# A change to a kernel

A Trainium2 kernel in Tile for eight cores. Each change is traced through the code before it is run; then its result is given, and at the end why.

## The inputs

From the reference program:

~~~python
D_MODEL = 1024
BATCH = 1
SEQ = 512
DEPTH = 1
PLE_DIM = 256
CONV_WIDTH = 1024
CONV_K = 3
N_HEADS = 4
QK_DIM = 1024
V_DIM = 2048
DK = QK_DIM // N_HEADS
DV = V_DIM // N_HEADS
CHUNK = 64
EPS = 1e-6
SPLIT_SIZES = (CONV_WIDTH, CONV_WIDTH, CONV_WIDTH, CONV_WIDTH,
               QK_DIM, QK_DIM, V_DIM, V_DIM, V_DIM, N_HEADS, N_HEADS,
               D_MODEL, D_MODEL)
N_IN = sum(SPLIT_SIZES)
SPLIT_POINTS = tuple(int(s) for s in np.cumsum(SPLIT_SIZES)[:-1])
kernel_name = "hybrid_shortconv_mlstm_gated_merge"
_drawn_inputs = setup_float32
def setup_float32(seed: int = 0) -> dict:
    key = jax.random.key(0)
    ks = jax.random.split(key, 16)
    nrm = jax.random.normal
    f32 = jnp.float32
    x = nrm(ks[0], (BATCH, SEQ, D_MODEL), f32)
    p = nrm(ks[1], (DEPTH, BATCH, SEQ, PLE_DIM), f32)
    g_mix = 1.0 + 0.02 * nrm(ks[2], (DEPTH, D_MODEL), f32)
    w_in = nrm(ks[3], (DEPTH, D_MODEL, N_IN), f32) * D_MODEL ** -0.5
    conv_w = nrm(ks[4], (DEPTH, CONV_K, CONV_WIDTH), f32) * CONV_K ** -0.5
    conv_b = 0.02 * nrm(ks[5], (DEPTH, CONV_WIDTH), f32)
    w_a_out = nrm(ks[6], (DEPTH, CONV_WIDTH, D_MODEL), f32) * CONV_WIDTH ** -0.5
    gb_noise = 0.1 * nrm(ks[7], (DEPTH, 2 * N_HEADS), f32)
    f_offset = jnp.concatenate([jnp.zeros((N_HEADS,), f32), jnp.linspace(3.0, 6.0, N_HEADS, dtype=f32)])
    b_gates = gb_noise + f_offset
    g_head = 1.0 + 0.02 * nrm(ks[8], (DEPTH, V_DIM), f32)
    w_b_out = nrm(ks[9], (DEPTH, V_DIM, D_MODEL), f32) * V_DIM ** -0.5
    w_o = nrm(ks[10], (DEPTH, D_MODEL, D_MODEL), f32) * D_MODEL ** -0.5
    g_ple = 1.0 + 0.02 * nrm(ks[11], (DEPTH, D_MODEL), f32)
    w_ple_gate = nrm(ks[12], (DEPTH, D_MODEL, D_MODEL), f32) * D_MODEL ** -0.5
    w_ple = nrm(ks[13], (DEPTH, PLE_DIM, D_MODEL), f32) * PLE_DIM ** -0.5
    g_final = 1.0 + 0.02 * nrm(ks[14], (D_MODEL,), f32)
    return {"x": x, "p": p, "g_mix": g_mix, "w_in": w_in, "conv_w": conv_w,
            "conv_b": conv_b, "w_a_out": w_a_out, "b_gates": b_gates,
            "g_head": g_head, "w_b_out": w_b_out, "w_o": w_o, "g_ple": g_ple,
            "w_ple_gate": w_ple_gate, "w_ple": w_ple, "g_final": g_final}
def setup_float32(seed=0):
    import zlib
    import numpy as np
    out = dict(_drawn_inputs(seed))
    spreads = {}
    factors = {'g_mix': 4.185,
     'conv_b': 44.696,
     'g_head': 64.0,
     'g_ple': 64.0,
     'g_final': 8.251,
     'p': 8.0,
     'w_ple_gate': 8.0,
     'w_ple': 8.0}
    for name, (base, spread) in spreads.items():
        noise = np.random.default_rng([zlib.crc32(name.encode()), seed]).standard_normal(out[name].shape)
        drawn = base * np.exp(spread * noise) if base else spread * noise
        out[name] = __import__('jax').numpy.asarray(drawn.astype(out[name].dtype))
    for name, factor in factors.items():
        out[name] = (out[name] * factor).astype(out[name].dtype)
    return out
def setup_inputs():
    return {k: jnp.asarray(v).astype(jnp.bfloat16) for k, v in setup_float32(0).items()}
~~~

## The kernel

This version passes the check below.

~~~python
import math
from contextlib import ExitStack
import concourse.bass as bass
from concourse import mybir
F32 = mybir.dt.float32
F16 = mybir.dt.float16
BF16 = mybir.dt.bfloat16
ACT = mybir.ActivationFunctionType
OP = mybir.AluOpType
AX = mybir.AxisListType
ALL = ("core_a", "core_b", "hbm")
S, D, KB, TB, TL = 512, 1024, 8, 4, 64
EPS = 1e-6
NF = 14
NWARM = 11
OFF = dict(xa=0, ba=1024, ca=2048, za=3072, q=4096, k=5120, v=6144, o=8192, zb=10240,
           gates=12288, ga=12296, gb=13320)
def input_shard_spec():
    return {
        "p": (None, None, ALL, None),
        "conv_w": (None, None, ALL),
        "conv_b": (None, ALL),
        "g_head": (None, ALL),
    }
def kernel(tc, ins, outs):
    nc = tc.nc
    pe, dve, act, pool, sp = nc.tensor, nc.vector, nc.scalar, nc.gpsimd, nc.sync
    ET = mybir.EngineType
    pid = nc.partition_id()
    hd = (pid >> 1).with_bounds(min_val=0, max_val=3)
    par = (pid & 1).with_bounds(min_val=0, max_val=1)
    out = outs[0]
    win = ins["w_in"][0].rearrange("(k p) n -> p k n", p=128)
    ALLC = [list(range(8))]
    def after(later, earlier):
        tc.add_manual_dep(later.ins, earlier.ins.name,
                          mybir.DependencyInfo(mybir.DependencyClass.Sync, mybir.DependencyReason.DATA),
                          reason="load order")
    with ExitStack() as st:
        cp = st.enter_context(tc.sbuf_pool(name="const", bufs=1))
        wp = st.enter_context(tc.sbuf_pool(name="wts", bufs=1))
        bp = st.enter_context(tc.sbuf_pool(name="big", bufs=1))
        kp = st.enter_context(tc.sbuf_pool(name="work", bufs=2))
        pp = st.enter_context(tc.psum_pool(name="psum", bufs=8))
        st.enter_context(tc.manual_schedule(engines={ET.PE, ET.SP, ET.DVE, ET.Activation}))
        w1 = ExitStack()
        w1p = w1.enter_context(tc.sbuf_pool(name="w1", bufs=1))
        def psum(shape=(128, 512), dt=F32):
            return pp.tile(list(shape), dt, name="ps", tag="ps")
        def ft(nm, shape=(128, S)):
            return kp.tile(list(shape), F32, name=nm, tag="f", bufs=NF)
        u_snd = bp.tile([128, 8, 2, TL], BF16, name="u_snd")
        u_rcv = bp.tile([128, 8, 2, TL], BF16, name="u_rcv")
        ya_snd = bp.tile([128, 8, TL], BF16, name="ya_snd")
        ya_rcv = bp.tile([128, 8, TL], BF16, name="ya_rcv")
        sg_snd = bp.tile([128, 8, 2, TL], BF16, name="sg_snd")
        sg_rcv = bp.tile([128, 8, 2, TL], BF16, name="sg_rcv")
        st_snd = bp.tile([128, TB], F32, name="st_snd")
        st_rcv = bp.tile([128, 8, TB], F32, name="st_rcv")
        o_snd = bp.tile([TL, D], BF16, name="o_snd")
        cst = ExitStack()
        cc = cst.enter_context(tc.collective(replica_groups=ALLC, sems=4,
                                            shared_outs=[u_rcv[:], ya_rcv[:], sg_rcv[:], st_rcv[:]]))
        xt = w1p.tile([128, TB, D], BF16, name="xt")
        for tb in range(TB):
            (sp if tb % 2 == 0 else act).dma_start(
                out=xt[:, tb, :], in_=ins["x"][0, tb * 128:(tb + 1) * 128, :])
        gmx = cp.tile([8, 128], BF16, name="gmx")
        act.dma_start(out=gmx[:], in_=ins["g_mix"][0].rearrange("(a b) -> a b", b=128))
        loads = []
        def chain(ins_, depth):
            if len(loads) >= depth:
                after(ins_, loads[-depth])
            loads.append(ins_)
        wv = w1p.tile([128, KB, 264], BF16, name="wv")
        sp.dma_start(out=wv[:, :, 0:256], in_=win[:, :, bass.ds(OFF["v"] + pid * 256, 256)])
        sp.dma_start(out=wv[:, :, 256:264], in_=win[:, :, OFF["gates"]:OFF["gates"] + 8])
        bgb = cp.tile([128, 8], BF16, name="bgb")
        sp.dma_start(out=bgb[:], in_=ins["b_gates"][0:1, :].to_broadcast([128, 8]))
        def load_w(nm, off, n):
            w = w1p.tile([128, KB, n], BF16, name="w_" + nm)
            chain(sp.dma_start(out=w[:], in_=win[:, :, bass.ds(off, n)]), 4)
            return w
        wk = load_w("k", OFF["k"] + hd * 256, 256)
        wq = load_w("q", OFF["q"] + hd * 256, 256)
        wo_ = load_w("o", OFF["o"] + pid * 256, 256)
        wzb = load_w("zb", OFF["zb"] + pid * 256, 256)
        vecs = cp.tile([128, 128], BF16, name="vecs")
        dve.memset(vecs[:], 0.0)
        sp.dma_start(out=vecs[0:8, :], in_=ins["g_ple"][0].rearrange("(a b) -> a b", b=128))
        sp.dma_start(out=vecs[8:11, :], in_=ins["conv_w"][0])
        sp.dma_start(out=vecs[11:12, :], in_=ins["conv_b"][:, :])
        sp.dma_start(out=vecs[12:14, :], in_=ins["g_head"][0].rearrange("(a b) -> a b", b=128))
        sp.dma_start(out=vecs[14:22, :], in_=ins["g_final"][:].rearrange("(a b) -> a b", b=128))
        GPLE, CW, CB, GH, GF = 0, 8, 11, 12, 14
        wcv = {n: load_w(n, OFF[n] + pid * 128, 128) for n in ("xa", "ca", "ba", "za")}
        wgg = load_w("gg", OFF["ga"] + par * 1024 + hd * 256, 256)
        pown = cp.tile([TL, 256], BF16, name="pown")
        sp.dma_start(out=pown[:], in_=ins["p"][0, 0])
        xown = bp.tile([128, D], BF16, name="xown")
        pool.memset(xown[TL:, :], 0.0)
        sp.dma_start(out=xown[0:TL, :], in_=ins["x"][0, bass.ds(pid * TL, TL), :])
        wple = wp.tile([128, 2, D], BF16, name="wple")
        chain(sp.dma_start(out=wple[:], in_=ins["w_ple"][0].rearrange("(k p) n -> p k n", p=128)), 3)
        def load_full(nm, src, kb):
            w = wp.tile([128, kb, D], BF16, name="f_" + nm)
            v = src.rearrange("(k p) n -> p k n", p=128)
            for i in range(kb):
                chain(sp.dma_start(out=w[:, i, :], in_=v[:, i, :]), 4)
            return w
        wb = load_full("wb", ins["w_b_out"][0], 16)
        wa = load_full("wa", ins["w_a_out"][0], 8)
        wo = load_full("wo", ins["w_o"][0], 8)
        wg = load_full("wg", ins["w_ple_gate"][0], 8)
        act.preload_act_table_set("natural_log_exp_and_others")
        warm = cp.tile([128, 512], BF16, name="warm")
        dve.memset(warm[:], 0.0)
        nhalf = cp.tile([128, 4], F32, name="nhalf")
        dve.memset(nhalf[:], -0.5)
        def ident(dt, nm):
            t = cp.tile([128, 128], dt, name=nm)
            dve.memset(t[:], 0.0)
            pool.affine_select(out=t[:], in_=t[:], compare_op=OP.not_equal, fill=1.0, base=0,
                               pattern=[[-1, 128]], channel_multiplier=1)
            return t
        idb = ident(BF16, "idb")
        id16 = ident(F16, "id16")
        id32 = ident(F32, "id32")
        mask = cp.tile([128, 128], F32, name="mask")
        dve.memset(mask[:], 0.0)
        pool.affine_select(out=mask[:], in_=mask[:], compare_op=OP.is_ge, fill=-1e30, base=0,
                           pattern=[[1, 128]], channel_multiplier=-1)
        ones32 = cp.tile([128, 512], F32, name="ones32")
        dve.memset(ones32[:], 1.0)
        onesb = cp.tile([128, 128], BF16, name="onesb")
        dve.memset(onesb[:], 1.0)
        d1 = kp.tile([128, TL], F32, name="d1", bufs=1)
        dve.memset(d1[:], 0.0)
        ups = kp.tile([128, S + 2], F32, name="ups", bufs=1)
        dve.memset(ups[:, 0:2], 0.0)
        wps = psum()
        def warmup(n):
            for i in range(n):
                pe.matmul(wps[:], lhsT=warm[:, 0:128], rhs=warm[:], start=True, stop=True)
        warmup(NWARM)
        gmp = psum((128, 8), BF16)
        pe.transpose(gmp[:], gmx[:], idb[0:8, 0:8])
        gmT = cp.tile([128, 8], F32, name="gmT")
        dve.tensor_copy(gmT[:], gmp[:])
        ss = kp.tile([128, TB], F32, name="ss", bufs=1)
        rr = kp.tile([128, TB], F32, name="rr", bufs=1)
        hT = bp.tile([128, KB, S], F16, name="hT")
        vsb = bp.tile([128, TB, 256], F16, name="vsb")
        gr = kp.tile([128, TB, 8], F32, name="gr", bufs=1)
        dgs = {}
        def sumsq(tb):
            junk = kp.tile([128, D], BF16, name="junk", tag="f", bufs=NF)
            act.activation(junk[:], xt[:, tb, :], ACT.Square, accum_out=ss[:, tb:tb + 1])
        def norm_r(tb):
            dve.tensor_scalar(rr[:, tb:tb + 1], ss[:, tb:tb + 1], 1.0 / D, EPS, op0=OP.mult, op1=OP.add)
            pool.tensor_tensor(rr[:, tb:tb + 1], rr[:, tb:tb + 1], nhalf[:, 0:1], op=OP.pow)
        def norm_d(tb):
            dgs[tb] = kp.tile([128, 128], F16, name="dg", bufs=4)
            dve.tensor_scalar(dgs[tb][:], id16[:], rr[:, tb:tb + 1], None, op0=OP.mult)
        def tr(tb, h):
            ps = psum((128, 4, 128))
            for k in range(4):
                kb = h * 4 + k
                pe.matmul(ps[:, k, :], lhsT=xt[:, tb, kb * 128:(kb + 1) * 128], rhs=dgs[tb][:],
                          start=True, stop=True)
            return ps
        def evac(tb, h, ps):
            if h == 0 or tb < 2:
                dve.tensor_tensor(hT[:, h * 4:h * 4 + 4, tb * 128:(tb + 1) * 128], ps[:],
                                  gmT[:, h * 4:h * 4 + 4].unsqueeze(2).to_broadcast([128, 4, 128]), op=OP.mult)
            else:
                for k in range(4):
                    act.activation(hT[:, h * 4 + k, tb * 128:(tb + 1) * 128], ps[:, k, :], ACT.Copy,
                                   scale=gmT[:, h * 4 + k:h * 4 + k + 1])
        def vproj(tb):
            ps = psum((128, 264))
            for kb in range(KB):
                pe.matmul(ps[:], lhsT=hT[:, kb, tb * 128:(tb + 1) * 128], rhs=wv[:, kb, :],
                          start=kb == 0, stop=kb == KB - 1)
            return ps
        def vevac(tb, ps):
            dve.tensor_tensor(gr[:, tb, :], ps[:, 256:264], bgb[:], op=OP.add)
            act.copy(vsb[:, tb, :], ps[:, 0:256])
        for tb in range(TB):
            sumsq(tb)
        norm_r(0)
        norm_d(0)
        t00, t01 = tr(0, 0), tr(0, 1)
        norm_r(1)
        evac(0, 0, t00)
        norm_d(1)
        t10, t11 = tr(1, 0), tr(1, 1)
        evac(0, 1, t01)
        norm_r(2)
        evac(1, 0, t10)
        norm_d(2)
        v0 = vproj(0)
        t20, t21 = tr(2, 0), tr(2, 1)
        evac(1, 1, t11)
        norm_r(3)
        evac(2, 0, t20)
        evac(2, 1, t21)
        norm_d(3)
        v1 = vproj(1)
        t30, t31 = tr(3, 0), tr(3, 1)
        vevac(0, v0)
        evac(3, 0, t30)
        evac(3, 1, t31)
        vevac(1, v1)
        vevac(2, vproj(2))
        vevac(3, vproj(3))
        def proj(w, j=0):
            ps = psum()
            for kb in range(KB):
                pe.matmul(ps[:], lhsT=w[:, kb, j * 128:(j + 1) * 128], rhs=hT[:, kb, :],
                          start=kb == 0, stop=kb == KB - 1)
            return ps
        il = kp.tile([128, 2, TB], F32, name="il", bufs=1)
        fr = kp.tile([128, TB], F32, name="fr", bufs=1)
        dve.tensor_copy(fr[:], gr[:, :, bass.ds(hd + 4, 1)].squeeze(2))
        dve.tensor_copy(il[:, 0, :], gr[:, :, bass.ds(hd, 1)].squeeze(2))
        fa = kp.tile([128, TB], F32, name="fa", bufs=1)
        act.activation(fa[:], fr[:], ACT.Abs)
        act.activation(fa[:], fa[:], ACT.Exp, scale=-1.0)
        act.activation(fa[:], fa[:], ACT.Ln, bias=1.0)
        dve.scalar_tensor_tensor(out=il[:, 1, :], in0=fr[:], scalar=0.0, in1=fa[:],
                                 op0=OP.min, op1=OP.subtract)
        qT = bp.tile([128, 2, S], F16, name="qT")
        kT = bp.tile([128, 2, S], F16, name="kT")
        act.copy(kT[:, 0, :], proj(wk, 0)[:])
        gps = [psum(), psum()]
        for gi in (1, 0):
            for tb in range(TB):
                pe.matmul(gps[gi][:, tb * 128:(tb + 1) * 128],
                          lhsT=il[:, gi, tb:tb + 1].to_broadcast([128, 128]), rhs=id32[:],
                          start=True, stop=True)
        Fc = ft("Fc")
        dve.tensor_tensor_scan(Fc[:], ones32[:], gps[1][:], 0.0, op0=OP.mult, op1=OP.add)
        g = ft("g")
        dve.tensor_tensor(g[:], gps[0][:], Fc[:], op=OP.subtract)
        M = ft("M")
        dve.tensor_tensor_scan(M[:], g[:], g[:], -3.0e38, op0=OP.max, op1=OP.max)
        act.copy(kT[:, 1, :], proj(wk, 1)[:])
        gc = kp.tile([128, TB], F32, name="gc", bufs=1)
        def diag_of(dst, src, j):
            jk = kp.tile([128, 128], F32, name="jk")
            dve.scalar_tensor_tensor(out=jk[:], in0=src[:, j * 128:(j + 1) * 128], scalar=1.0, in1=id32[:],
                                     op0=OP.mult, op1=OP.mult, accum_out=dst[:, j:j + 1])
        for j in range(TB):
            diag_of(gc, g, j)
        dve.tensor_scalar(gc[:], gc[:], -math.log(16.0), None, op0=OP.add)
        nM = ft("nM", (128, TB, 128))
        dve.tensor_tensor(nM[:], mask[:].unsqueeze(1).to_broadcast([128, TB, 128]),
                          M[:].rearrange("p (a b) -> p a b", b=128), op=OP.subtract)
        W = []
        for j in range(TB):
            w = ft("W%d" % j, (128, S - 128 * j))
            act.activation(w[:, 0:128], nM[:, j, :], ACT.Exp, bias=gc[:, j:j + 1])
            if j < TB - 1:
                act.activation(w[:, 128:], M[:, (j + 1) * 128:], ACT.Exp, bias=gc[:, j:j + 1], scale=-1.0)
            W.append(w)
        act.copy(qT[:, 0, :], proj(wq, 0)[:])
        dve.tensor_copy(qT[:, 1, :], proj(wq, 1)[:])
        P = []
        for j in range(TB):
            n = S - 128 * j
            sps = psum((128, n))
            for d in range(2):
                pe.matmul(sps[:], lhsT=kT[:, d, j * 128:(j + 1) * 128], rhs=qT[:, d, j * 128:],
                          start=d == 0, stop=d == 1)
            pj = kp.tile([128, n], BF16, name="P%d" % j, bufs=1)
            dve.tensor_tensor(pj[:], sps[:], W[j][:], op=OP.mult)
            P.append(pj)
        mm = ft("mm")
        dve.tensor_tensor(mm[:], Fc[:], M[:], op=OP.add)
        mc = kp.tile([128, TB], F32, name="mc", bufs=1)
        for j in range(TB):
            diag_of(mc, mm, j)
        em = kp.tile([128, TB], F32, name="em", bufs=1)
        act.activation(em[:], mc[:], ACT.Exp, scale=-1.0)
        vps = psum((128, 128), BF16)
        pe.transpose(vps[:], vecs[:], idb[:])
        vec = cp.tile([128, 24], F32, name="vec")
        dve.tensor_copy(vec[:], vps[:, 0:24])
        gh4 = cp.tile([128, 2], F32, name="gh4")
        dve.tensor_scalar(gh4[:], vec[:, GH:GH + 2], 0.25, None, op0=OP.mult)
        nps = [psum(), psum()]
        sqs = []
        for b in range(2):
            for j in range(TB):
                pe.matmul(nps[b][:, j * 128:], lhsT=vsb[:, j, b * 128:(b + 1) * 128], rhs=P[j][:],
                          start=j == 0, stop=j == TB - 1)
            sq = kp.tile([128, S], BF16, name="sq")
            act.activation(sq[:], nps[b][:], ACT.Square, scale=512.0 ** -0.5)
            sqs.append(sq)
        dps = psum((128, 2, TB))
        for tb in range(TB):
            for j in range(tb + 1):
                pe.matmul(dps[:, 0, tb:tb + 1], lhsT=P[j][:, (tb - j) * 128:(tb - j + 1) * 128], rhs=onesb[:, 0:1],
                          start=j == 0, stop=j == tb)
        da = kp.tile([128, TB], F32, name="da", bufs=1)
        act.activation(da[:], dps[:, 0, :], ACT.Abs)
        dve.tensor_tensor(da[:], da[:], em[:], op=OP.max)
        dm2 = kp.tile([128, TB], F32, name="dm2", bufs=1)
        dve.scalar_tensor_tensor(out=dm2[:], in0=da[:], scalar=0.5 * EPS, in1=da[:], op0=OP.mult, op1=OP.mult)
        to, tz, Bg = [None] * 2, [None] * 2, [None] * 2
        def gate_o(b):
            ps = proj(wo_, b)
            to[b] = ft("to")
            act.activation(to[b][:], ps[:], ACT.Tanh, scale=0.5)
        def gate_z(b):
            ps = proj(wzb, b)
            tz[b] = ft("tz")
            act.activation(tz[b][:], ps[:], ACT.Tanh, scale=0.5)
            A = ft("A")
            dve.scalar_tensor_tensor(out=A[:], in0=to[b][:], scalar=1.0, in1=ps[:], op0=OP.add, op1=OP.mult)
            dve.tensor_scalar(tz[b][:], tz[b][:], 1.0, gh4[:, b:b + 1], op0=OP.add, op1=OP.mult)
            Bg[b] = ft("Bt%d" % b)
            (pool if b == 0 else dve).tensor_tensor(Bg[b][:], A[:], tz[b][:], op=OP.mult)
        gate_o(0)
        qps = psum((128, TB))
        for tb in range(TB):
            for b in range(2):
                pe.matmul(qps[:, tb:tb + 1], lhsT=sqs[b][:, tb * 128:(tb + 1) * 128], rhs=onesb[:, 0:1],
                          start=b == 0, stop=b == 1)
        dve.tensor_tensor(st_snd[:], qps[:], dm2[:], op=OP.add)
        inc = cc.remote_dma_broadcast_einops(st_rcv[:], st_snd[:], remote_sem=cc.sems[0], repeat="R p c -> S p R c")
        cc.wait_inc(cc.sems[0], inc, acquire=[st_rcv[:]])
        gate_z(0)
        gate_o(1)
        rh = kp.tile([128, TB], F32, name="rh", bufs=1)
        h2 = (hd * 2).with_bounds(min_val=0, max_val=6)
        h3 = (hd * 2 + 1).with_bounds(min_val=1, max_val=7)
        dve.tensor_tensor(rh[:], st_rcv[:, bass.ds(h2, 1), :].squeeze(1), st_rcv[:, bass.ds(h3, 1), :].squeeze(1),
                          op=OP.add)
        pool.tensor_tensor(rh[:], rh[:], nhalf[:], op=OP.pow)
        rps = psum()
        for tb in range(TB):
            d32 = kp.tile([128, 128], F32, name="d32", bufs=4)
            dve.tensor_scalar(d32[:], id32[:], rh[:, tb:tb + 1], None, op0=OP.mult)
            pe.matmul(rps[:, tb * 128:(tb + 1) * 128], lhsT=ones32[:, 0:128], rhs=d32[:], start=True, stop=True)
        gate_z(1)
        rhb = ft("rhb")
        act.copy(rhb[:], rps[:])
        for b in range(2):
            nr = ft("nr")
            dve.tensor_tensor(nr[:], nps[b][:], rhb[:], op=OP.mult)
            dve.tensor_tensor(u_snd[:, :, b, :], nr[:].rearrange("p (s t) -> p s t", t=TL),
                              Bg[b][:].rearrange("p (s t) -> p s t", t=TL), op=OP.mult)
        inc = cc.remote_dma_broadcast_einops(u_rcv[:], u_snd[:], remote_sem=cc.sems[1],
                                             rearrange="R p S b t -> S p R b t")
        cc.wait_inc(cc.sems[1], inc, acquire=[u_rcv[:]])
        ps = proj(wcv["xa"])
        xa = ft("xa")
        act.copy(xa[:], ps[:])
        ps = proj(wcv["ca"])
        dve.tensor_tensor(ups[:, 2:], ps[:], xa[:], op=OP.mult)
        yc = ft("yc")
        pool.tensor_scalar(yc[:], ups[:, 0:S], vec[:, CW:CW + 1], vec[:, CB:CB + 1], op0=OP.mult, op1=OP.add)
        for j in (1, 2):
            dve.scalar_tensor_tensor(out=yc[:], in0=ups[:, j:j + S], scalar=vec[:, CW + j:CW + j + 1],
                                     in1=yc[:], op0=OP.mult, op1=OP.add)
        ps = proj(wcv["za"])
        tza = ft("tza")
        act.activation(tza[:], ps[:], ACT.Tanh, scale=0.5)
        dve.scalar_tensor_tensor(out=tza[:], in0=tza[:], scalar=1.0, in1=ps[:], op0=OP.add, op1=OP.mult)
        dve.scalar_tensor_tensor(out=tza[:], in0=tza[:], scalar=0.5, in1=yc[:], op0=OP.mult, op1=OP.mult)
        ps = proj(wcv["ba"])
        dve.tensor_tensor(ya_snd[:].rearrange("p s t -> p (s t)"), tza[:], ps[:], op=OP.mult)
        inc = cc.remote_dma_broadcast_einops(ya_rcv[:], ya_snd[:], remote_sem=cc.sems[2],
                                             rearrange="R p S t -> S p R t")
        cc.wait_inc(cc.sems[2], inc, acquire=[ya_rcv[:]])
        for j in range(2):
            ps = proj(wgg, j)
            tg = ft("tg")
            act.activation(tg[:], ps[:], ACT.Tanh, scale=0.5)
            dve.tensor_scalar(sg_snd[:, :, j, :], tg[:].rearrange("p (s t) -> p s t", t=TL), 0.5, 0.5,
                              op0=OP.mult, op1=OP.add)
        inc = cc.remote_dma_broadcast_einops(sg_rcv[:], sg_snd[:], remote_sem=cc.sems[3],
                                             rearrange="R p S j t -> S p R j t")
        cc.wait_inc(cc.sems[3], inc, acquire=[sg_rcv[:]])
        sgv = sg_rcv[:].rearrange("p (h g) j t -> p g h j t", g=2)
        dgf = cp.tile([128, KB, 128], BF16, name="dgf")
        for m in range(KB):
            dve.tensor_scalar(dgf[:, m, :], idb[:], vec[:, GF + m:GF + m + 1], None, op0=OP.mult)
        cst.close()
        w1.close()
        op_ = st.enter_context(tc.sbuf_pool(name="o", bufs=1, reuse_waits="tile"))
        o_rcv = op_.tile([TL, 8, D], BF16, name="o_rcv")
        c2 = st.enter_context(tc.collective(replica_groups=ALLC, sems=1, shared_outs=[o_rcv[:]]))
        H = 4
        def halves():
            return [psum((128, H, TL)) for _ in range(2)]
        ptp = psum((128, 2, TL), BF16)
        for j in range(2):
            pe.transpose(ptp[:, j, :], pown[:, j * 128:(j + 1) * 128], idb[0:TL, 0:TL])
        pT = kp.tile([128, 2, TL], BF16, name="pT", bufs=1)
        dve.tensor_copy(pT[:], ptp[:])
        x1p = halves()
        for m in range(KB):
            pe.matmul(x1p[m // H][:, m % H, :], lhsT=xown[:, m * 128:(m + 1) * 128], rhs=idb[:, 0:TL],
                      start=m % H == 0, stop=False, skip_group_check=True)
        plp = psum((128, KB, TL))
        for m in range(KB):
            for j in range(2):
                pe.matmul(plp[:, m, :], lhsT=wple[:, j, m * 128:(m + 1) * 128], rhs=pT[:, j, :],
                          start=j == 0, stop=j == 1)
        plh = ft("plh", (128, KB, TL))
        act.activation(plh[:], plp[:], ACT.Copy, scale=0.5)
        ybp = halves()
        for m in range(KB):
            for r in range(8):
                for b in range(2):
                    pe.matmul(ybp[m // H][:, m % H, :], lhsT=wb[:, r * 2 + b, m * 128:(m + 1) * 128],
                              rhs=u_rcv[:, r, b, :], start=r == 0 and b == 0, stop=r == 7 and b == 1)
        yap = halves()
        def mul_g(nm, src, gate, h):
            t = ft(nm, (128, H, TL))
            dve.tensor_tensor(t[:].rearrange("p (a j) t -> p a j t", j=2),
                              src[h][:].rearrange("p (a j) t -> p a j t", j=2),
                              sgv[:, gate, 2 * h:2 * h + 2], op=OP.mult)
            return t
        mg = [kp.tile([128, H, TL], BF16, name="mg%d" % h, bufs=1) for h in range(2)]
        m2 = [mul_g("m2%d" % h, ybp, 1, h) for h in range(2)]
        for m in range(KB):
            h = m // H
            for r in range(8):
                pe.matmul(yap[h][:, m % H, :], lhsT=wa[:, r, m * 128:(m + 1) * 128], rhs=ya_rcv[:, r, :],
                          start=r == 0, stop=r == 7)
            if m % H == H - 1:
                m1 = mul_g("m1%d" % h, yap, 0, h)
                dve.tensor_tensor(mg[h][:], m1[:], m2[h][:], op=OP.add)
        for h in range(2):
            for m in range(KB):
                for r in range(H):
                    pe.matmul(x1p[m // H][:, m % H, :], lhsT=wo[:, h * H + r, m * 128:(m + 1) * 128],
                              rhs=mg[h][:, r, :], start=False, stop=h == 1 and r == H - 1, skip_group_check=True)
        xg = [kp.tile([128, H, TL], BF16, name="xg%d" % h, bufs=1) for h in range(2)]
        sq1 = [kp.tile([128, H, TL], BF16, name="sq1%d" % h, bufs=1) for h in range(2)]
        xpl = [ft("xpl%d" % h, (128, H, TL)) for h in range(2)]
        zp = [psum((128, 2, TL)) for _ in range(4)]
        r1c = psum((TL, 1))
        r1b = psum((128, TL))
        r1 = kp.tile([TL, 1], F32, name="r1", bufs=1)
        r1s = kp.tile([128, TL], F32, name="r1s", bufs=1)
        def scale_x(h):
            dve.tensor_tensor(xg[h][:], x1p[h][:], vec[:, GPLE + h * H:GPLE + (h + 1) * H].unsqueeze(2)
                              .to_broadcast([128, H, TL]), op=OP.mult)
            act.activation(sq1[h][:], x1p[h][:], ACT.Square)
        def zmm(m, h):
            for r in range(H):
                pe.matmul(zp[m // 2][:, m % 2, :], lhsT=wg[:, h * H + r, m * 128:(m + 1) * 128],
                          rhs=xg[h][:, r, :], start=h == 0 and m % 2 == 0 and r == 0,
                          stop=h == 1 and r == H - 1, skip_group_check=True)
        scale_x(0)
        scale_x(1)
        for m in range(KB):
            zmm(m, 0)
        for m in range(KB):
            pe.matmul(r1c[:], lhsT=sq1[m // H][:, m % H, :], rhs=onesb[:, 0:1], start=m == 0, stop=m == KB - 1)
        dve.tensor_scalar(r1[:], r1c[:], 1.0 / D, EPS, op0=OP.mult, op1=OP.add)
        pool.tensor_tensor(r1[:], r1[:], nhalf[0:TL, 0:1], op=OP.pow)
        for h in (0, 1):
            dve.tensor_tensor(xpl[h][:], x1p[h][:], plh[:, h * H:(h + 1) * H, :], op=OP.add)
        dve.tensor_scalar(d1[0:TL, :], id32[0:TL, 0:TL], r1[:], None, op0=OP.mult)
        for m in range(KB):
            if m == 6:
                pe.matmul(r1b[:], lhsT=ones32[:, 0:128], rhs=d1[:], start=True, stop=True)
            zmm(m, 1)
        act.copy(r1s[:], r1b[:])
        zr = [kp.tile([128, 2, TL], F32, name="zr", bufs=4) for _ in range(4)]
        x2s = [kp.tile([128, 2, TL], BF16, name="x2", bufs=4) for _ in range(4)]
        sq2s = [kp.tile([128, 2, TL], BF16, name="sq2", bufs=4) for _ in range(4)]
        def z_a(i):
            dve.tensor_tensor(zr[i][:], zp[i][:], r1s[:].unsqueeze(1).to_broadcast([128, 2, TL]), op=OP.mult)
            act.activation(zr[i][:], zr[i][:], ACT.Tanh, scale=0.5)
        def z_b(i):
            dve.tensor_tensor(zr[i][:], zr[i][:], plh[:, 2 * i:2 * i + 2, :], op=OP.mult)
            dve.tensor_tensor(x2s[i][:], zr[i][:], xpl[i // 2][:, (i % 2) * 2:(i % 2) * 2 + 2, :], op=OP.add)
        def z_c(i):
            act.activation(sq2s[i][:], x2s[i][:], ACT.Square)
        z_a(0)
        z_a(1)
        z_b(0)
        z_a(2)
        z_c(0)
        z_b(1)
        z_a(3)
        z_c(1)
        z_b(2)
        z_c(2)
        z_b(3)
        z_c(3)
        otp = [psum((TL, 512)) for _ in range(2)]
        r2c = psum((TL, 1))
        for i in range(4):
            for j in range(2):
                m = 2 * i + j
                pe.matmul(otp[m // 4][:, (m % 4) * 128:(m % 4 + 1) * 128], lhsT=x2s[i][:, j, :], rhs=dgf[:, m, :],
                          start=True, stop=True)
            for j in range(2):
                pe.matmul(r2c[:], lhsT=sq2s[i][:, j, :], rhs=onesb[:, 0:1], start=i == 0 and j == 0,
                          stop=i == 3 and j == 1)
        r2 = kp.tile([TL, 1], F32, name="r2", bufs=1)
        dve.tensor_scalar(r2[:], r2c[:], 1.0 / D, EPS, op0=OP.mult, op1=OP.add)
        pool.tensor_tensor(r2[:], r2[:], nhalf[0:TL, 0:1], op=OP.pow)
        dve.tensor_scalar(o_snd[:, 0:512], otp[0][:], r2[:], None, op0=OP.mult)
        act.activation(o_snd[:, 512:], otp[1][:], ACT.Copy, scale=r2[:])
        inc = c2.remote_dma_broadcast_einops(o_rcv[:], o_snd[:], remote_sem=c2.sems[0], repeat="R p f -> S p R f")
        c2.wait_inc(c2.sems[0], inc, acquire=[o_rcv[:]])
        sp.dma_start(out=out[0].rearrange("(r p) f -> p r f", p=TL), in_=o_rcv[:])
~~~

## The check

Each version is built for the chip and then run in the instruction-level simulator with its race detector on. The run must end, and the outputs must be finite and agree with the reference within bounds. A version can fail by a data race, a semaphore race, a deadlock, NaN or inf, wrong values, a read of memory that it has not written, or a refusal by the build. The simulator fills memory that was never written with NaN and refuses most reads of bytes that still belong to an earlier tile. Tile gives a tile its slot at its first write; tiles of one tag take their slots in the order in which the code first writes them, while other ready work may be reordered; a deadlock over slots is found when the kernel is built. The race detector takes semaphore waits and drains, with what follows from them, as order. Queue order serves between TensorE's matmuls and transposes, except in the row-tile case below; on another engine it does not order a compute instruction's write after an earlier compute instruction's read, whatever the distance. It also counts as data races, when nothing orders them, two engines on one PSUM bank and 32-partition quadrant, reads included; two matmuls from different row tiles of one tiling mode into one bank and quadrant; and two Pool instructions in which different Q7 cores both read or both write the same 16 partitions, the cores being counted from each operand's start partition. A wait on an engine's compute instruction covers its earlier compute instructions. Most reads of SBUF or PSUM bytes last written under another tensor's name are refused, padding included.

## Change 1, to the kernel above

~~~diff
--- before.py
+++ after.py
@@ -2,6 +2,7 @@
 from contextlib import ExitStack
 import concourse.bass as bass
 from concourse import mybir
+from concourse.libnrt import PhysicalAddress, get_dma_mask_from_physical, logical_to_physical_core_id
 F32 = mybir.dt.float32
 F16 = mybir.dt.float16
 BF16 = mybir.dt.bfloat16
@@ -15,6 +16,12 @@
 NWARM = 11
 OFF = dict(xa=0, ba=1024, ca=2048, za=3072, q=4096, k=5120, v=6144, o=8192, zb=10240,
            gates=12288, ga=12296, gb=13320)
+def peer(arm, r):
+    phys = logical_to_physical_core_id(arm.logical - arm.logical % 8 + r, arm.node_id_4, trn_type="TRN2")
+    return PhysicalAddress.from_phys(phys), get_dma_mask_from_physical(int(arm) % 128, phys)
+def send(cc, sem, arm, r, dst, src):
+    pa, mask = peer(arm, r)
+    cc.remote_dma(dst, src, remote_sem=sem, pid=pa.pnc, routing_id=pa.rid, dma_engine_mask=mask)
 def input_shard_spec():
     return {
         "p": (None, None, ALL, None),
@@ -58,9 +65,10 @@
         st_snd = bp.tile([128, TB], F32, name="st_snd")
         st_rcv = bp.tile([128, 8, TB], F32, name="st_rcv")
         o_snd = bp.tile([TL, D], BF16, name="o_snd")
+        qk = bp.tile([128, 2, 2, S], F16, name="qk")
         cst = ExitStack()
-        cc = cst.enter_context(tc.collective(replica_groups=ALLC, sems=4,
-                                            shared_outs=[u_rcv[:], ya_rcv[:], sg_rcv[:], st_rcv[:]]))
+        cc = cst.enter_context(tc.collective(replica_groups=ALLC, sems=5,
+                                            shared_outs=[qk[:], u_rcv[:], ya_rcv[:], sg_rcv[:], st_rcv[:]]))
         xt = w1p.tile([128, TB, D], BF16, name="xt")
         for tb in range(TB):
             (sp if tb % 2 == 0 else act).dma_start(
@@ -81,8 +89,7 @@
             w = w1p.tile([128, KB, n], BF16, name="w_" + nm)
             chain(sp.dma_start(out=w[:], in_=win[:, :, bass.ds(off, n)]), 4)
             return w
-        wk = load_w("k", OFF["k"] + hd * 256, 256)
-        wq = load_w("q", OFF["q"] + hd * 256, 256)
+        wqk = load_w("qk", OFF["q"] + par * 1024 + hd * 256, 256)
         wo_ = load_w("o", OFF["o"] + pid * 256, 256)
         wzb = load_w("zb", OFF["zb"] + pid * 256, 256)
         vecs = cp.tile([128, 128], BF16, name="vecs")
@@ -130,6 +137,10 @@
         dve.memset(mask[:], 0.0)
         pool.affine_select(out=mask[:], in_=mask[:], compare_op=OP.is_ge, fill=-1e30, base=0,
                            pattern=[[1, 128]], channel_multiplier=-1)
+        tri = cp.tile([128, 128], F32, name="tri")
+        dve.memset(tri[:], 1.0)
+        pool.affine_select(out=tri[:], in_=tri[:], compare_op=OP.is_ge, fill=0.0, base=0,
+                           pattern=[[1, 128]], channel_multiplier=-1)
         ones32 = cp.tile([128, 512], F32, name="ones32")
         dve.memset(ones32[:], 1.0)
         onesb = cp.tile([128, 128], BF16, name="onesb")
@@ -142,11 +153,11 @@
         def warmup(n):
             for i in range(n):
                 pe.matmul(wps[:], lhsT=warm[:, 0:128], rhs=warm[:], start=True, stop=True)
-        warmup(NWARM)
+        warmup(9)
         gmp = psum((128, 8), BF16)
         pe.transpose(gmp[:], gmx[:], idb[0:8, 0:8])
         gmT = cp.tile([128, 8], F32, name="gmT")
-        dve.tensor_copy(gmT[:], gmp[:])
+        warmup(2)
         ss = kp.tile([128, TB], F32, name="ss", bufs=1)
         rr = kp.tile([128, TB], F32, name="rr", bufs=1)
         hT = bp.tile([128, KB, S], F16, name="hT")
@@ -190,27 +201,30 @@
             sumsq(tb)
         norm_r(0)
         norm_d(0)
+        dve.tensor_copy(gmT[:], gmp[:])
         t00, t01 = tr(0, 0), tr(0, 1)
+        for i in range(4):
+            pe.matmul(wps[:, 0:256], lhsT=warm[:, 0:128], rhs=warm[:, 0:256], start=True, stop=True)
         norm_r(1)
         evac(0, 0, t00)
         norm_d(1)
         t10, t11 = tr(1, 0), tr(1, 1)
+        norm_r(2)
         evac(0, 1, t01)
-        norm_r(2)
-        evac(1, 0, t10)
         norm_d(2)
         v0 = vproj(0)
         t20, t21 = tr(2, 0), tr(2, 1)
+        evac(1, 0, t10)
+        norm_r(3)
         evac(1, 1, t11)
-        norm_r(3)
+        norm_d(3)
+        t30, t31 = tr(3, 0), tr(3, 1)
+        v1 = vproj(1)
         evac(2, 0, t20)
         evac(2, 1, t21)
-        norm_d(3)
-        v1 = vproj(1)
-        t30, t31 = tr(3, 0), tr(3, 1)
-        vevac(0, v0)
         evac(3, 0, t30)
         evac(3, 1, t31)
+        vevac(0, v0)
         vevac(1, v1)
         vevac(2, vproj(2))
         vevac(3, vproj(3))
@@ -230,33 +244,41 @@
         act.activation(fa[:], fa[:], ACT.Ln, bias=1.0)
         dve.scalar_tensor_tensor(out=il[:, 1, :], in0=fr[:], scalar=0.0, in1=fa[:],
                                  op0=OP.min, op1=OP.subtract)
-        qT = bp.tile([128, 2, S], F16, name="qT")
-        kT = bp.tile([128, 2, S], F16, name="kT")
-        act.copy(kT[:, 0, :], proj(wk, 0)[:])
+        def qkproj(j):
+            (act.copy if j == 0 else dve.tensor_copy)(qk[:, bass.ds(par, 1), j, :].squeeze(1), proj(wqk, j)[:])
+        qkproj(0)
+        fps = psum((128, TB))
+        for tb in range(TB):
+            pe.matmul(fps[:, tb:tb + 1], lhsT=tri[:], rhs=il[:, 1, tb:tb + 1], start=True, stop=tb == 0)
+            for j in range(tb):
+                pe.matmul(fps[:, tb:tb + 1], lhsT=ones32[:, 0:128], rhs=il[:, 1, j:j + 1], start=False,
+                          stop=j == tb - 1)
         gps = [psum(), psum()]
         for gi in (1, 0):
             for tb in range(TB):
                 pe.matmul(gps[gi][:, tb * 128:(tb + 1) * 128],
                           lhsT=il[:, gi, tb:tb + 1].to_broadcast([128, 128]), rhs=id32[:],
                           start=True, stop=True)
+        Fcol = kp.tile([128, TB], F32, name="Fcol", bufs=1)
+        dve.tensor_copy(Fcol[:], fps[:])
+        gc = kp.tile([128, TB], F32, name="gc", bufs=1)
+        dve.scalar_tensor_tensor(out=gc[:], in0=il[:, 0, :], scalar=-math.log(16.0), in1=Fcol[:],
+                                 op0=OP.add, op1=OP.subtract)
         Fc = ft("Fc")
         dve.tensor_tensor_scan(Fc[:], ones32[:], gps[1][:], 0.0, op0=OP.mult, op1=OP.add)
         g = ft("g")
         dve.tensor_tensor(g[:], gps[0][:], Fc[:], op=OP.subtract)
         M = ft("M")
         dve.tensor_tensor_scan(M[:], g[:], g[:], -3.0e38, op0=OP.max, op1=OP.max)
-        act.copy(kT[:, 1, :], proj(wk, 1)[:])
-        gc = kp.tile([128, TB], F32, name="gc", bufs=1)
-        def diag_of(dst, src, j):
-            jk = kp.tile([128, 128], F32, name="jk")
-            dve.scalar_tensor_tensor(out=jk[:], in0=src[:, j * 128:(j + 1) * 128], scalar=1.0, in1=id32[:],
-                                     op0=OP.mult, op1=OP.mult, accum_out=dst[:, j:j + 1])
-        for j in range(TB):
-            diag_of(gc, g, j)
-        dve.tensor_scalar(gc[:], gc[:], -math.log(16.0), None, op0=OP.add)
         nM = ft("nM", (128, TB, 128))
         dve.tensor_tensor(nM[:], mask[:].unsqueeze(1).to_broadcast([128, TB, 128]),
                           M[:].rearrange("p (a b) -> p a b", b=128), op=OP.subtract)
+        qkproj(1)
+        for arm in tc.SwitchCoreId([ET.Pool], n=128):
+            me = arm.logical % 8
+            send(cc, cc.sems[4], arm, me ^ 1, qk[:, me & 1], qk[:, me & 1])
+            cc.wait_inc(cc.sems[4], bin(peer(arm, me ^ 1)[1]).count("1"), acquire=[qk[:]])
+        qT, kT = qk[:, 0], qk[:, 1]
         W = []
         for j in range(TB):
             w = ft("W%d" % j, (128, S - 128 * j))
@@ -264,8 +286,36 @@
             if j < TB - 1:
                 act.activation(w[:, 128:], M[:, (j + 1) * 128:], ACT.Exp, bias=gc[:, j:j + 1], scale=-1.0)
             W.append(w)
-        act.copy(qT[:, 0, :], proj(wq, 0)[:])
-        dve.tensor_copy(qT[:, 1, :], proj(wq, 1)[:])
+        Mcol = kp.tile([128, TB], F32, name="Mcol", bufs=1)
+        for j in range(TB):
+            jk = kp.tile([128, 128], F32, name="jk")
+            dve.scalar_tensor_tensor(out=jk[:], in0=M[:, j * 128:(j + 1) * 128], scalar=1.0, in1=id32[:],
+                                     op0=OP.mult, op1=OP.mult, accum_out=Mcol[:, j:j + 1])
+        dve.tensor_tensor(Mcol[:], Mcol[:], Fcol[:], op=OP.add)
+        em = kp.tile([128, TB], F32, name="em", bufs=1)
+        act.activation(em[:], Mcol[:], ACT.Exp, scale=-1.0)
+        vps = psum((128, 128), BF16)
+        pe.transpose(vps[:], vecs[:], idb[:])
+        vec = cp.tile([128, 24], F32, name="vec")
+        dve.tensor_copy(vec[:], vps[:, 0:24])
+        gh4 = cp.tile([128, 2], F32, name="gh4")
+        dve.tensor_scalar(gh4[:], vec[:, GH:GH + 2], 0.25, None, op0=OP.mult)
+        to, tz, Bg = [None] * 2, [None] * 2, [None] * 2
+        def gate_o(b):
+            ps = proj(wo_, b)
+            to[b] = ft("to")
+            act.activation(to[b][:], ps[:], ACT.Tanh, scale=0.5)
+        def gate_z(b):
+            ps = pz if b else proj(wzb, b)
+            tz[b] = ft("tz")
+            act.activation(tz[b][:], ps[:], ACT.Tanh, scale=0.5)
+            A = ft("A")
+            dve.scalar_tensor_tensor(out=A[:], in0=to[b][:], scalar=1.0, in1=ps[:], op0=OP.add, op1=OP.mult)
+            dve.tensor_scalar(tz[b][:], tz[b][:], 1.0, gh4[:, b:b + 1], op0=OP.add, op1=OP.mult)
+            Bg[b] = ft("Bt%d" % b)
+            pool.tensor_tensor(Bg[b][:], A[:], tz[b][:], op=OP.mult)
+        gate_o(0)
+        gate_z(0)
         P = []
         for j in range(TB):
             n = S - 128 * j
@@ -276,19 +326,7 @@
             pj = kp.tile([128, n], BF16, name="P%d" % j, bufs=1)
             dve.tensor_tensor(pj[:], sps[:], W[j][:], op=OP.mult)
             P.append(pj)
-        mm = ft("mm")
-        dve.tensor_tensor(mm[:], Fc[:], M[:], op=OP.add)
-        mc = kp.tile([128, TB], F32, name="mc", bufs=1)
-        for j in range(TB):
-            diag_of(mc, mm, j)
-        em = kp.tile([128, TB], F32, name="em", bufs=1)
-        act.activation(em[:], mc[:], ACT.Exp, scale=-1.0)
-        vps = psum((128, 128), BF16)
-        pe.transpose(vps[:], vecs[:], idb[:])
-        vec = cp.tile([128, 24], F32, name="vec")
-        dve.tensor_copy(vec[:], vps[:, 0:24])
-        gh4 = cp.tile([128, 2], F32, name="gh4")
-        dve.tensor_scalar(gh4[:], vec[:, GH:GH + 2], 0.25, None, op0=OP.mult)
+        gate_o(1)
         nps = [psum(), psum()]
         sqs = []
         for b in range(2):
@@ -308,21 +346,7 @@
         dve.tensor_tensor(da[:], da[:], em[:], op=OP.max)
         dm2 = kp.tile([128, TB], F32, name="dm2", bufs=1)
         dve.scalar_tensor_tensor(out=dm2[:], in0=da[:], scalar=0.5 * EPS, in1=da[:], op0=OP.mult, op1=OP.mult)
-        to, tz, Bg = [None] * 2, [None] * 2, [None] * 2
-        def gate_o(b):
-            ps = proj(wo_, b)
-            to[b] = ft("to")
-            act.activation(to[b][:], ps[:], ACT.Tanh, scale=0.5)
-        def gate_z(b):
-            ps = proj(wzb, b)
-            tz[b] = ft("tz")
-            act.activation(tz[b][:], ps[:], ACT.Tanh, scale=0.5)
-            A = ft("A")
-            dve.scalar_tensor_tensor(out=A[:], in0=to[b][:], scalar=1.0, in1=ps[:], op0=OP.add, op1=OP.mult)
-            dve.tensor_scalar(tz[b][:], tz[b][:], 1.0, gh4[:, b:b + 1], op0=OP.add, op1=OP.mult)
-            Bg[b] = ft("Bt%d" % b)
-            (pool if b == 0 else dve).tensor_tensor(Bg[b][:], A[:], tz[b][:], op=OP.mult)
-        gate_o(0)
+        pz = proj(wzb, 1)
         qps = psum((128, TB))
         for tb in range(TB):
             for b in range(2):
@@ -331,20 +355,27 @@
         dve.tensor_tensor(st_snd[:], qps[:], dm2[:], op=OP.add)
         inc = cc.remote_dma_broadcast_einops(st_rcv[:], st_snd[:], remote_sem=cc.sems[0], repeat="R p c -> S p R c")
         cc.wait_inc(cc.sems[0], inc, acquire=[st_rcv[:]])
-        gate_z(0)
-        gate_o(1)
+        gate_z(1)
+        ps = proj(wcv["xa"])
+        xa = ft("xa")
+        act.copy(xa[:], ps[:])
+        ps = proj(wcv["ca"])
         rh = kp.tile([128, TB], F32, name="rh", bufs=1)
         h2 = (hd * 2).with_bounds(min_val=0, max_val=6)
         h3 = (hd * 2 + 1).with_bounds(min_val=1, max_val=7)
         dve.tensor_tensor(rh[:], st_rcv[:, bass.ds(h2, 1), :].squeeze(1), st_rcv[:, bass.ds(h3, 1), :].squeeze(1),
                           op=OP.add)
         pool.tensor_tensor(rh[:], rh[:], nhalf[:], op=OP.pow)
+        dve.tensor_tensor(ups[:, 2:], ps[:], xa[:], op=OP.mult)
+        yc = ft("yc")
+        dve.tensor_scalar(yc[:], ups[:, 0:S], vec[:, CW:CW + 1], vec[:, CB:CB + 1], op0=OP.mult, op1=OP.add)
+        d32 = [kp.tile([128, 128], F32, name="d32", bufs=4) for _ in range(TB)]
+        for tb in range(TB):
+            dve.tensor_scalar(d32[tb][:], id32[:], rh[:, tb:tb + 1], None, op0=OP.mult)
+        ps = proj(wcv["za"])
         rps = psum()
         for tb in range(TB):
-            d32 = kp.tile([128, 128], F32, name="d32", bufs=4)
-            dve.tensor_scalar(d32[:], id32[:], rh[:, tb:tb + 1], None, op0=OP.mult)
-            pe.matmul(rps[:, tb * 128:(tb + 1) * 128], lhsT=ones32[:, 0:128], rhs=d32[:], start=True, stop=True)
-        gate_z(1)
+            pe.matmul(rps[:, tb * 128:(tb + 1) * 128], lhsT=ones32[:, 0:128], rhs=d32[tb][:], start=True, stop=True)
         rhb = ft("rhb")
         act.copy(rhb[:], rps[:])
         for b in range(2):
@@ -355,26 +386,26 @@
         inc = cc.remote_dma_broadcast_einops(u_rcv[:], u_snd[:], remote_sem=cc.sems[1],
                                              rearrange="R p S b t -> S p R b t")
         cc.wait_inc(cc.sems[1], inc, acquire=[u_rcv[:]])
-        ps = proj(wcv["xa"])
-        xa = ft("xa")
-        act.copy(xa[:], ps[:])
-        ps = proj(wcv["ca"])
-        dve.tensor_tensor(ups[:, 2:], ps[:], xa[:], op=OP.mult)
-        yc = ft("yc")
-        pool.tensor_scalar(yc[:], ups[:, 0:S], vec[:, CW:CW + 1], vec[:, CB:CB + 1], op0=OP.mult, op1=OP.add)
+        tza = ft("tza")
+        act.activation(tza[:], ps[:], ACT.Tanh, scale=0.5)
+        dve.scalar_tensor_tensor(out=tza[:], in0=tza[:], scalar=1.0, in1=ps[:], op0=OP.add, op1=OP.mult)
         for j in (1, 2):
             dve.scalar_tensor_tensor(out=yc[:], in0=ups[:, j:j + S], scalar=vec[:, CW + j:CW + j + 1],
                                      in1=yc[:], op0=OP.mult, op1=OP.add)
-        ps = proj(wcv["za"])
-        tza = ft("tza")
-        act.activation(tza[:], ps[:], ACT.Tanh, scale=0.5)
-        dve.scalar_tensor_tensor(out=tza[:], in0=tza[:], scalar=1.0, in1=ps[:], op0=OP.add, op1=OP.mult)
         dve.scalar_tensor_tensor(out=tza[:], in0=tza[:], scalar=0.5, in1=yc[:], op0=OP.mult, op1=OP.mult)
         ps = proj(wcv["ba"])
         dve.tensor_tensor(ya_snd[:].rearrange("p s t -> p (s t)"), tza[:], ps[:], op=OP.mult)
         inc = cc.remote_dma_broadcast_einops(ya_rcv[:], ya_snd[:], remote_sem=cc.sems[2],
                                              rearrange="R p S t -> S p R t")
         cc.wait_inc(cc.sems[2], inc, acquire=[ya_rcv[:]])
+        ptp = psum((128, 2, TL), BF16)
+        for j in range(2):
+            pe.transpose(ptp[:, j, :], pown[:, j * 128:(j + 1) * 128], idb[0:TL, 0:TL])
+        pT = kp.tile([128, 2, TL], BF16, name="pT", bufs=1)
+        dve.tensor_copy(pT[:], ptp[:])
+        dgf = cp.tile([128, KB, 128], BF16, name="dgf")
+        for m in range(KB):
+            dve.tensor_scalar(dgf[:, m, :], idb[:], vec[:, GF + m:GF + m + 1], None, op0=OP.mult)
         for j in range(2):
             ps = proj(wgg, j)
             tg = ft("tg")
@@ -385,9 +416,6 @@
                                              rearrange="R p S j t -> S p R j t")
         cc.wait_inc(cc.sems[3], inc, acquire=[sg_rcv[:]])
         sgv = sg_rcv[:].rearrange("p (h g) j t -> p g h j t", g=2)
-        dgf = cp.tile([128, KB, 128], BF16, name="dgf")
-        for m in range(KB):
-            dve.tensor_scalar(dgf[:, m, :], idb[:], vec[:, GF + m:GF + m + 1], None, op0=OP.mult)
         cst.close()
         w1.close()
         op_ = st.enter_context(tc.sbuf_pool(name="o", bufs=1, reuse_waits="tile"))
@@ -396,11 +424,6 @@
         H = 4
         def halves():
             return [psum((128, H, TL)) for _ in range(2)]
-        ptp = psum((128, 2, TL), BF16)
-        for j in range(2):
-            pe.transpose(ptp[:, j, :], pown[:, j * 128:(j + 1) * 128], idb[0:TL, 0:TL])
-        pT = kp.tile([128, 2, TL], BF16, name="pT", bufs=1)
-        dve.tensor_copy(pT[:], ptp[:])
         x1p = halves()
         for m in range(KB):
             pe.matmul(x1p[m // H][:, m % H, :], lhsT=xown[:, m * 128:(m + 1) * 128], rhs=idb[:, 0:TL],
@@ -511,6 +534,14 @@
         pool.tensor_tensor(r2[:], r2[:], nhalf[0:TL, 0:1], op=OP.pow)
         dve.tensor_scalar(o_snd[:, 0:512], otp[0][:], r2[:], None, op0=OP.mult)
         act.activation(o_snd[:, 512:], otp[1][:], ACT.Copy, scale=r2[:])
-        inc = c2.remote_dma_broadcast_einops(o_rcv[:], o_snd[:], remote_sem=c2.sems[0], repeat="R p f -> S p R f")
-        c2.wait_inc(c2.sems[0], inc, acquire=[o_rcv[:]])
+        for arm in tc.SwitchCoreId([ET.Pool], n=128):
+            me = arm.logical % 8
+            send(c2, c2.sems[0], arm, 0, o_rcv[:, me], o_snd[:])
+            if me == 0:
+                n = 0
+                for r in range(8):
+                    n += bin(get_dma_mask_from_physical(
+                        logical_to_physical_core_id(arm.logical + r, arm.node_id_4, trn_type="TRN2"),
+                        int(arm) % 128)).count("1")
+                c2.wait_inc(c2.sems[0], n, acquire=[o_rcv[:]])
         sp.dma_start(out=out[0].rearrange("(r p) f -> p r f", p=TL), in_=o_rcv[:])
~~~

### Trace

1. Hunks in diff order.
- Import and `peer`/`send`: helpers for one-to-one remote DMA.
- `qk` [128,2,2,512] F16, 4096 bytes per partition, replaces `qT`+`kT` (2 × 2048). The first collective gets `sems=5` and `qk[:]` in `shared_outs`.
- `wqk`, one 256-column load, replaces `wk` and `wq`.
- `tri` constant, 512 bytes.
- Warmup is split 9+2, `gmT` copy moves after `norm_d(0)`, four more matmuls write `wps`.
- Norm, transpose and evacuation order is reshuffled (tag `ps`).
- `qkproj`, `fps`, `Fcol` and the new `gc`; `diag_of` is removed.
- Pool switch sends and waits on `cc.sems[4]`.
- `Mcol`, `em`, `vec` and gates move up; `pz` is held.
- `rh`, conv and `d32` reorder; `ptp` and `pT` move before `cst.close()`, and `dgf`, already before it, moves further up.
- The final broadcast becomes a gather to rank 0 on `c2.sems[0]`.

2. PSUM slots at the front, eight in tag `ps`. `tr(3)` needs `norm_d(3)`, which follows `evac(1,1)` on DVE, and that needs only t11, issued earlier. `vproj(1)` reads hT of tb=1, evacuated before `norm_d(3)`. There is no cycle.

3. Is `gmT` read before it is written? `dve.tensor_copy(gmT[:], gmp[:])` precedes `evac(0, 0, t00)` in the code, so its writer is registered first.

4. Does `fps` sum correctly? `tri` keeps 1.0 where m − k ≥ 0, so column tb gets the prefix sum within the block; `ones32` adds the blocks j < tb. At tb=0 there is one matmul with start and stop. At tb=1 start clears the bank's bits, not its data, and one add follows; tb=3 has three adds, the last with `stop=j == tb - 1`. Groups are sequential on disjoint columns, so a cleared bit on a finished column loses nothing. `gc` = (i − log 16) − F equals the old diagonal of `g` minus log 16. `em` is exp(−(M+F)) as before. Only rounding differs.

5. Pair exchange. The offset is 4096 + par·1024 + hd·256: an even core loads q, an odd core k, same head. Core 2 writes `qk[:,0]`, sends that half to core 3, and receives into `qk[:,1]`. The local write touches only half par, the peer only half 1−par, so the bytes are disjoint. Both cores send before waiting, so neither waits on the other's wait. `qT, kT = qk[:, 0], qk[:, 1]` are read after `acquire=[qk[:]]`. The count uses the outgoing mask, where the incoming one is meant. The helper's body is not printed, and for a symmetric pair the bit counts would be expected to match; this stays a small doubt.

6. Tag `f`, 14 slots. Four junk, Fc, g, M, nM, W0–W3, to0, tz0 fill it; A0 onward reuse the junk slots. A1 takes Fc, Bt1 takes g, xa takes M, whose last reader is the `Mcol` diagonal, earlier on DVE. yc takes nM. rhb, the nr pair and tza take slots among those of to0, tz0, A0 and W0–W3, all read earlier. None waits on a later reader.

7. Middle PSUM. `pz` is held from before `qps` until `gate_z(1)`; `nps` twice until `u_snd`. With xa, ca, za and rps the live set is at most eight, since pz and qps are read on DVE/ACT before the `rh` wait. The ca result is held across the `st_rcv` wait, but the send for that wait needs only `qps` and `dm2`. `gate_z(0)` evaluates `pz if b else proj(wzb, b)` without touching `pz`. That closes.

8. Conv and early moves. `yc` moves to DVE and reads `vec`, written long before; the first two columns of `ups` were zeroed. `ptp` reads `pown` and `idb`, both in `cp`, and `dgf` reads `vec`; all written. Pool takes only SBUF operands in `Bg`, which is legal.

9. Final gather. In the arm for me=3, `send(c2, c2.sems[0], arm, 0, o_rcv[:, me], o_snd[:])` writes rank 0's `o_rcv[:, 3]`. All eight arms target r=0. So rank 0 receives rows 0 to 7, and on ranks 1 to 7 no instruction writes `o_rcv`. Only `if me == 0` holds `c2.wait_inc(..., acquire=[o_rcv[:]])`; the removed lines wrote and waited on every core.

10. Is the reader limited to rank 0? `sp.dma_start(out=out[0].rearrange(...), in_=o_rcv[:])` stands after the loop, at the outer indentation, so every core issues it. Core 5 reads 64 partitions × 8 × 1024 × 2 = 16384 bytes per partition of `o_rcv`, never written there under that name.

11. What lies in those bytes? `o_rcv` comes from pool `o`, opened after `w1.close()` with `reuse_waits="tile"`, so it would be expected to lie where the `w1` tiles lay: `xt` (8192 bytes), `wv` (4224), `wqk` (4096). Those were last written under other names; any byte outside them would be another tile's or unwritten NaN. Either way the read lacks a writer. No printed line fills `o_rcv` elsewhere, and `shared_outs` only names it.

12. Rank 0's own wait: n sums the mask bits of eight incoming masks in sender-to-receiver order, its own included. No mismatch shows.

13. Weighing. The exchange, slots and arithmetic hold on the printed lines. The unconditional output DMA on cores 1 to 7 reads a tile with no writer, on every schedule. Whether only core 0's output is compared does not change that the read is made. The forecast is a refusal of a stale or unwritten read at the last DMA; the remaining doubt is whether the check runs that read on the other cores as it does on core 0.

Verdict before the run: it reads memory that it has not written, or goes out of bounds (chance of passing: 24 in 100).

### Result

The version read memory that it had not written, or went out of bounds.

~~~text
concourse.bass_interp.WorkerFailure: Worker process crashed during simulation: 3 (exit code 1), 5 (exit code 1)
Worker 3 raised RuntimeError: Attempt to read data for sbuf tensor o_rcv_987 (id: 113) accessed memory that's potentially conflicting with
- xt_134 (line 72, id: 16)
- wv_141 (line 83, id: 18)
- w_qk_146 (line 89, id: 20)
~~~

## Trying a fix

Steps 9 to 11 found it: workers 3 and 5 read `o_rcv_987`, which only rank 0 receives, over bytes last written as `xt_134`, `wv_141` and `w_qk_146`. The repair confines the output DMA to the `me == 0` arm, on Pool because the switch covers only that engine.

~~~diff
--- before.py
+++ after.py
@@ -545,3 +545,3 @@
                         int(arm) % 128)).count("1")
                 c2.wait_inc(c2.sems[0], n, acquire=[o_rcv[:]])
-        sp.dma_start(out=out[0].rearrange("(r p) f -> p r f", p=TL), in_=o_rcv[:])
+                pool.dma_start(out=out[0].rearrange("(r p) f -> p r f", p=TL), in_=o_rcv[:])
~~~

Only rank 0 now reads `o_rcv`, and a dependent inside the arm waits for that arm's count, which covers all eight senders. Cores 1 to 7 keep their send and read nothing. The main risk is that the check compares the output of every core, since seven of them now leave `out` unwritten. A smaller risk is a Pool DMA inside the switch arms. Earlier parts ran up to the last DMA, which speaks for them. Chance of passing: 71 in 100.

The patched version passed the check.

The run confirms that core 0's wait covers its read and that the check passes with `out` unwritten on cores 1 to 7; the patched version was not run on a chip. The patch cures the fault and keeps the gather. It gives up `out` on those cores and moves the DMA from SP to Pool. The cause says "workers 3 and 5 read `o_rcv_987`": the message prints that read for worker 3 alone.

## Why change 1 failed

The deciding rule, no read of bytes last written under another tensor's name, is the checker's. Before the change the broadcast filled every core's `o_rcv`, and each core's wait covered its read. After it, the join pads the other arms up to rank 0's count, so the read after the switch is released on cores 1 to 7 without any transfer. On a chip (not run) those cores would copy old bytes into `out`; whether that spoils the result depends on how `out` is placed and collected, which is not printed.

The trace in hindsight. Steps 9 and 10 decided it, and they hold. Step 11 adds the bytes: its three tiles, 16512 bytes together against 16384, are those that the message lists. The result settles the doubt of step 13 for worker 3, which made the read and was refused; worker 5 crashed too, though its error is not printed. Step 5's doubt over the outgoing mask rested on an unprinted helper. The patched version keeps that line and passes in simulation, which settles nothing for the chip.

To carry over. When a broadcast to every core becomes a gather to one rank, check that each later reader of the receive buffer is limited to that rank, or that something else fills the buffer on the other ranks; announcing the count only in that rank's arm does not limit the read after the join.
